# A change to a kernel

A Trainium2 kernel in raw Bass. Each change is traced through the code before it is run; then its result is given, and at the end why.

## The inputs

From the reference program:

~~~python
D_MODEL = 1024
BATCH = 1
SEQ = 1024
DEPTH = 1
DEC_BATCH = 8
DEC_SEQ = 8
PAST_LEN = 4096
PAGE_SIZE = 128
GLA_HEADS = 4
GLA_DV = D_MODEL // (2 * GLA_HEADS)
GLA_DK = GLA_DV // 2
GLA_GATE_RANK = 16
GLA_GATE_NORMALIZER = 16.0
GLA_CHUNK = 64
DIFF_HEADS = 4
DIFF_DV = D_MODEL // (2 * DIFF_HEADS)
DIFF_DH = DIFF_DV // 2
ROPE_THETA = 10000.0
Q_BLOCK = 128
_FF_RAW = -(-8 * D_MODEL // 3)
D_FF = -(-_FF_RAW // 256) * 256
PLE_DIM = 256
EPS = 1e-6
GLA_WIDTH = GLA_HEADS * GLA_DV
DIFF_WIDTH = DIFF_HEADS * DIFF_DV
MIX_WIDTH = GLA_WIDTH + DIFF_WIDTH
IN_SIZES = (GLA_HEADS * GLA_DK, GLA_HEADS * GLA_DK, GLA_WIDTH, GLA_WIDTH, GLA_GATE_RANK,
            DIFF_HEADS * 2 * DIFF_DH, DIFF_HEADS * 2 * DIFF_DH, DIFF_WIDTH)
IN_WIDTH = sum(IN_SIZES)
kernel_name = 'hybrid_gla_diffattn_step'
F32 = jnp.float32
_drawn_inputs = setup_inputs
def setup_inputs(seed: int = 0) -> dict:
    key = jax.random.key(seed)
    ks = iter(jax.random.split(key, 40))
    n_pages = PAST_LEN // PAGE_SIZE
    n_pool = (DEC_BATCH * n_pages * 5) // 4
    def nrm(shape, scale):
        return jax.random.normal(next(ks), shape, F32) * scale
    def gain(shape):
        return 1.0 + 0.05 * jax.random.normal(next(ks), shape, F32)
    perm = jax.random.permutation(next(ks), n_pool)
    page_table = perm[:DEC_BATCH * n_pages].reshape(DEC_BATCH, n_pages).astype(jnp.int32)
    return {
        'x_prompt': nrm((BATCH, SEQ, D_MODEL), 1.0),
        'x_sample': nrm((DEC_BATCH, DEC_SEQ, D_MODEL), 1.0),
        'p_prompt': nrm((DEPTH, BATCH, SEQ, PLE_DIM), 1.0),
        'p_sample': nrm((DEPTH, DEC_BATCH, DEC_SEQ, PLE_DIM), 1.0),
        'cache_k': nrm((DEPTH, n_pool, PAGE_SIZE, DIFF_HEADS, 2, DIFF_DH), 1.0),
        'cache_v': nrm((DEPTH, n_pool, PAGE_SIZE, DIFF_HEADS, DIFF_DV), 1.0),
        'state_gla': nrm((DEPTH, DEC_BATCH, GLA_HEADS, GLA_DK, GLA_DV), 1.0),
        'page_table': page_table,
        'attn_norm_g': gain((DEPTH, D_MODEL)),
        'w_in': nrm((DEPTH, D_MODEL, IN_WIDTH), D_MODEL ** -0.5),
        'w_gk2': nrm((DEPTH, GLA_GATE_RANK, GLA_HEADS * GLA_DK), GLA_GATE_RANK ** -0.5),
        'b_gk': nrm((DEPTH, GLA_HEADS * GLA_DK), 0.1),
        'q_norm_g': gain((DEPTH, DIFF_DH)),
        'k_norm_g': gain((DEPTH, DIFF_DH)),
        'lam_params': nrm((DEPTH, 4, DIFF_DH), 0.1),
        'gla_norm_g': gain((DEPTH, GLA_DV)),
        'diff_norm_g': gain((DEPTH, DIFF_DV)),
        'w_out': nrm((DEPTH, MIX_WIDTH, D_MODEL), MIX_WIDTH ** -0.5),
        'ffn_norm_g': gain((DEPTH, D_MODEL)),
        'w_ffn_gate': nrm((DEPTH, D_MODEL, D_FF), D_MODEL ** -0.5),
        'w_ffn_up': nrm((DEPTH, D_MODEL, D_FF), D_MODEL ** -0.5),
        'w_ffn_down': nrm((DEPTH, D_FF, D_MODEL), D_FF ** -0.5),
        'ple_norm_g': gain((DEPTH, D_MODEL)),
        'w_ple_gate': nrm((DEPTH, D_MODEL, D_MODEL), D_MODEL ** -0.5),
        'w_ple_proj': nrm((DEPTH, PLE_DIM, D_MODEL), PLE_DIM ** -0.5),
    }
def setup_inputs(seed=0):
    import zlib
    import numpy as np
    out = dict(_drawn_inputs(seed))
    spreads = {}
    factors = {'gla_norm_g': 3.152, 'ple_norm_g': 24.559, 'q_norm_g': 3.163, 'diff_norm_g': 3.203}
    for name, (base, spread) in spreads.items():
        noise = np.random.default_rng([zlib.crc32(name.encode()), seed]).standard_normal(out[name].shape)
        drawn = base * np.exp(spread * noise) if base else spread * noise
        out[name] = __import__('jax').numpy.asarray(drawn.astype(out[name].dtype))
    for name, factor in factors.items():
        out[name] = (out[name] * factor).astype(out[name].dtype)
    return out
~~~

## The kernel

This version passes the check below. Parts that the changes do not touch are left out, as marked.

~~~python
import math
from contextlib import ExitStack
import numpy as np
import concourse.bass as bass
from concourse import mybir
F32 = mybir.dt.float32
F32R = mybir.dt.float32r
I32 = mybir.dt.int32
ALU = mybir.AluOpType
ACT = mybir.ActivationFunctionType
AX = mybir.AxisListType
P = 128
D = 1024
NP = 1024
DB, DS = 8, 8
NS = DB * DS
SPAN = 364
T = 3 * SPAN
KT = D // P
# ... lines 20 to 23 left out
PLE = 256
# ... lines 25 to 29 left out
TT = NP // P + 1
# ... lines 31 to 53 left out
    def at(self, name, offset, shape, dtype=F32):
        size = 4 * int(np.prod(shape[1:]))
        offset = -(-offset // 32) * 32
        return self.nc.alloc_sbuf_tensor_at(name, shape, dtype, offset=offset), offset + -(-size // 32) * 32
TB = 4 * T
BASE = 16512
O_CONST = BASE
O_RAW = O_CONST + 6144
O_HL = O_RAW + 2 * 4096
O_RB = O_HL + 3 * 8192
O_XH = O_RB + 2 * TB
O_XL = O_XH + KT * TB
# ... lines 66 to 75 left out
    m.raw, _ = m.at("w_raw", O_RAW, [P, 2, KT, P])
    m.whi, _ = m.at("w_hi", O_HL, [P, 3, KT, P], F32R)
    m.wlo, _ = m.at("w_lo", O_HL + 3 * 4096, [P, 3, KT, P], F32R)
    m.xhi, _ = m.at("x_hi", O_XH, [P, KT, T], F32R)
    m.xlo, _ = m.at("x_lo", O_XL, [P, KT, T], F32R)
    m.x_in, _ = m.at("x_in", O_U, [P, TT, D])
# ... lines 82 to 91 left out
    s0, _ = m.at("stage0", O_RB - 1024, [P, TT, P])
    s1, _ = m.at("stage1", O_RB + 3584, [P, TT, P])
# ... lines 94 to 101 left out
def f32(ap):
    return ap.bitcast(F32)
def spans(ap):
    return ap.rearrange("p (c n) -> p c n", n=SPAN)
def product(pe, out, whi, wlo, xhi, xlo, ks, between=()):
    for n, k in enumerate(ks):
        for w, x in ((whi, xhi), (whi, xlo), (wlo, xhi)):
            for c in range(3):
                ins = pe.matmul(out[:, c, 0:SPAN], w(k), x(k)[:, c * SPAN:c * SPAN + SPAN],
                                start=n == 0 and w is whi and x is xhi, stop=n == len(ks) - 1 and w is wlo)
        if n in dict(between):
            for work in dict(between)[n]:
                work()
    return ins
def input_projection(nc, io, m, ps, scr, sems):
# ... lines 117 to 127 left out
    w_hi = sems("p1_w_hi")
    w_lo = sems("p1_w_lo")
    product_done = sems("p1_product_done")
    evacuated = sems("p1_evacuated")
# ... lines 132 to 149 left out
    dense, misc = ps["dense"], ps["misc"]
# ... lines 151 to 200 left out
    with nc.Block() as block:
        @block.sync
        def _(sp):
# ... lines 204 to 210 left out
            def v_dst(t):
                new, smp = (io["new_v_prompt"], io["new_v_sample"]) if t < 4 else (scr["gv_p"], scr["gv_s"])
# ... lines 213 to 300 left out
        def _(act):
# ... lines 302 to 345 left out
            for s in range(8, 17):
# ... lines 347 to 355 left out
                if s < 16:
# ... lines 357 to 360 left out
                    act.activation(spans(m.f[:, u]), dense[u][:, :, 0:SPAN], ACT.Copy).then_inc(evacuated, 1)
                    act.wait_ge(evacuated, s + 1)
# ... lines 363 to 365 left out
                else:
                    act.activation(spans(m.g[:, 0, :]), dense[0][:, :, 0:SPAN], ACT.Copy).then_inc(evacuated, 1)
# ... lines 368 to 392 left out
            for s in range(17, NT):
                u = s % 2
                act.wait_ge(product_done, s + 1)
                if s == 20:
                    act.wait_ge(roped, 8)
                act.activation(spans(m.g[:, row_of(s), :]), dense[u][:, :, 0:SPAN], ACT.Copy if s < NT - 1 else ACT.Silu
                               ).then_inc(evacuated, 1)
# ... lines 400 to 405 left out
                if s == 23:
                    act.wait_ge(evacuated, 24)
# ... lines 408 to 411 left out
        def _(pe):
# ... lines 413 to 425 left out
            def first_tile():
                pe.wait_ge(w_lo, 1)
# ... lines 428 to 435 left out
                ins.then_inc(product_done, 1)
            def dense_tile(s, u, between=(), first=False):
                pe.wait_ge(w_lo, s + 1)
                if not first:
                    pe.wait_ge(evacuated, s - 1)
                product(pe, dense[u], lambda k: m.whi[:, u, k, :], lambda k: m.wlo[:, u, k, :],
                        lambda k: m.xhi[:, k, :], lambda k: m.xlo[:, k, :], range(KT), between
                        ).then_inc(product_done, 1)
# ... lines 444 to 452 left out
            def v_turn(t, u):
                first, second, third = turn(m.f[:, u], t * 3 + XT, (XT + 3 * u) % 2)
                return [(1, [lambda: pe.wait_ge(evacuated, t + 1), first]), (3, [second]), (5, [third])]
# ... lines 456 to 484 left out
            def gate_input(n):
                pr, c = divmod(n, 3)
                if n == 0:
                    pe.wait_ge(gk2_in, 16)
                    pe.wait_ge(taken, plan["ss", 15] + 3)
                    pe.wait_ge(evacuated, 21)
# ... lines 491 to 498 left out
        def _(dve):
# ... lines 500 to 509 left out
            def lo(s, slot):
                dve.wait_ge(w_hi, s + 1)
                dve.tensor_tensor(m.wlo[:, slot], m.raw[:, slot], f32(m.whi[:, slot]), ALU.subtract
                                  ).then_inc(w_lo, 1)
# ... lines 514 to 631 left out
    m.o_rs, _ = m.at("gla_o_rstd", o, [P, H * NS])
# ... lines 633 to 642 left out
    m.eq, _ = m.at("gla_eq", o, [P, 2, 2, NP + NS])
# ... lines 644 to 646 left out
    m.keep, _ = m.at("gla_keep", o, [P, T])
# ... lines 648 to 698 left out
def gla(nc, io, m, ps, scr, sems):
# ... lines 700 to 710 left out
    dense, misc = ps["dense"], ps["misc"]
# ... lines 712 to 721 left out
    with nc.Block() as block:
# ... lines 723 to 751 left out
        def _(act):
            def copy_kd(c, u):
# ... lines 754 to 756 left out
                act.activation(m.kds[:, u], kd_bank, ACT.Copy).then_inc(s["kd_copied"], 1)
# ... lines 758 to 918 left out
        def _(dve):
# ... lines 920 to 944 left out
            def sample_queries(dst, kind, done):
                for e in range(2):
                    r = slice(DK * e, DK * e + DK)
                    dve.scalar_tensor_tensor(dst[r, e:H:2, :], m.eq[r, :, kind, NP:NP + NS], GLA_SC,
                                             m.g[r, Q_OF:Q_OF + 2, NP:NP + NS], ALU.mult, ALU.mult).then_inc(done, 1)
# ... lines 950 to 1056 left out
NG = NPG // 4
NKV = DB * NG
LAG = NG + 1
# ... lines 1060 to 1069 left out
class Ring:
    SLOTS = 3
    def __init__(self):
# ... lines 1073 to 1079 left out
        for t in range(STEPS):
# ... lines 1081 to 1083 left out
            b, last = divmod(t - LAG - NG, NG)
# ... lines 1085 to 1091 left out
            b, last = divmod(t - NG, NG)
            if last == 0 and 0 <= b < DB:
                use(("new_s", b), "dve")
    def slot(self, key):
# ... lines 1096 to 1101 left out
def load_pages(eng, ids, cache, ring, slot, sem, n):
    for p in range(4):
        page = eng.value_load(ids[0:1, 4 * n + p:4 * n + p + 1], min_val=0, max_val=POOL - 1)
        eng.dma_start(ring[:, slot, p:p + 1, :], cache[bass.ds(page, 1)].rearrange("o t f -> t o f")).then_inc(sem, 16)
# ... lines 1106 to 1112 left out
def attention(nc, io, m, ps, scr, sems):
# ... lines 1114 to 1151 left out
        a, _ = CONST_COLS["neg"]
        a += P if i % 2 == 0 else 0
        return m.consts[:, a:a + 2 * P].rearrange("p (b n) -> p b n", b=2)
    with nc.Block() as block:
# ... lines 1156 to 1203 left out
        def _(act):
# ... lines 1205 to 1218 left out
            def copy_weights(n, q):
# ... lines 1220 to 1224 left out
                act.activation(m.wt[:, a:b], W_BANK[:, 0:b - a], ACT.Copy).then_inc(s["wt_copied"], 1)
# ... lines 1226 to 1231 left out
            def take_keys(t, h):
# ... lines 1233 to 1235 left out
                act.activation(m.kt[:, t % 2, h, :], ring_bank(("keys", t, h)), ACT.Copy).then_inc(d["ring_act"], 1)
# ... lines 1237 to 1253 left out
            def copy_os(b):
                act.wait_ge(d["ring_filled"], ring.filled(("merge", b)))
                act.activation(m.os[:, b, :], ring_bank(("merge", b))[0:32, 0:DV], ACT.Copy).then_inc(d["ring_act"], 1)
# ... lines 1257 to 1571 left out
KH = 4
# ... lines 1573 to 1579 left out
NPROD, NUNIT, NEV = 11, 8, 9
GATE_TILES = FF // P
DOWN_GROUPS = ((0, 4), (8, 4), (16, 3))
DOWN_TILES = [(g, i) for g in range(len(DOWN_GROUPS)) for i in range(KT // 2)]
TILES = GATE_TILES + len(DOWN_TILES)
FIRST_OF = [GATE_TILES + g * (KT // 2) for g in range(len(DOWN_GROUPS))]
# ... lines 1586 to 1588 left out
X_HI_FIRST, X_RAW_FIRST = 12, 4
def half_tiles(t):
    return KH if t < GATE_TILES else DOWN_GROUPS[DOWN_TILES[t - GATE_TILES][0]][1]
def ffn_sems(sems):
    names = ("w_scaled w_hi w_lo s_added product_done p1_copied evacuated h_added g_scaled u_scaled silu_done z_done z_stored "
             "x_raw x_hi x_lo ss_full rb_ln rb_done new_h_hi new_h_lo new_h_sq new_h_sum")
    s = {n: sems("p6_" + n) for n in names.split()}
# ... lines 1596 to 1599 left out
def raw_of(m, t, unit):
    k = half_tiles(t)
    u, a = {A11: (0, 0), A12: (0, k), A21: (1, 0), A22: (1, k)}[unit]
    return m.raw[:, u, a:a + k, :]
# ... lines 1604 to 1612 left out
def unit_hi(act, m, s, t, unit):
    if t:
        act.wait_ge(s["product_done"], NPROD * (t - 1) + UNIT_FREE[unit])
# ... lines 1616 to 1619 left out
    act.activation(m.uhi[unit][:, 0:half_tiles(t), :], unit_source(m, t, unit), ACT.Copy).then_inc(s["w_hi"], 1)
def unit_lo(dve, m, s, t, unit):
    dve.wait_ge(s["w_hi"], NUNIT * t + unit + 1)
    n = half_tiles(t)
    dve.tensor_tensor(m.ulo[unit][:, 0:n, :], unit_source(m, t, unit), f32(m.uhi[unit][:, 0:n, :]), ALU.subtract
                      ).then_inc(s["w_lo"], 1)
def unit_sums(dve, m, s, t):
    for u in range(2):
        wait_raw(dve, s, t, u)
    if t:
        dve.wait_ge(s["w_lo"], NUNIT * t)
    for n, (out, a, b, op) in enumerate(((S1, A21, A22, ALU.add), (S3, A11, A21, ALU.subtract),
                                         (S2, S1, A11, ALU.subtract), (S4, A12, S2, ALU.subtract))):
# ... lines 1633 to 1635 left out
def cols(x, c):
    return x[:, c * SPAN:c * SPAN + SPAN]
def hcols(m, k0, c, n=KH):
    return m.h[:, k0:k0 + n, c * SPAN:c * SPAN + SPAN]
def dense_memory(m):
    m.h, o = m.at("h", O_U, [P, KT, T])
    second = O_U + KT * TB + 32
    m.xr, o = m.at("x_again", second, [P, TT, D])
    m.osqs, _ = m.at("sample_o_sq", O_U, [P, H * DV])
    both, o = m.at("rstd_and_products", O_RB, [P, 2, T])
    m.rb = m.acc = both[:, 0]
    m.p1, m.r, m.r7 = (both[:, 1, n * SPAN:n * SPAN + SPAN] for n in range(3))
    assert o <= O_XH, o
    group = 3 * KH * SPAN * 4
    parts = {}
    for name, dtype in (("", F32R), ("_raw", F32)):
        parts["hi" + name, 0], o = m.at("x_first_hi" + name, second, [P, 3, KH, SPAN], dtype)
        parts["lo" + name, 0], o = m.at("x_first_lo" + name, second + group, [P, 3, KH, SPAN], dtype)
        parts["hi" + name, 1], _ = m.at("x_second_hi" + name, O_XH, [P, 6, KH, SPAN], dtype)
        parts["lo" + name, 1], _ = m.at("x_second_lo" + name, O_XL, [P, 6, KH, SPAN], dtype)
    assert o == second + KT * TB and 2 * group == KT * TB
# ... lines 1657 to 1659 left out
    unit = KH * P * 4
    m.uhi, m.ulo = [], []
    for n, at in enumerate(UNIT_AT):
        start = O_HL + 2 * unit * at if at < 6 else o + 2 * unit * (at - 6)
        m.uhi.append(m.at(f"unit_hi{n}", start, [P, KH, P], F32R)[0])
        m.ulo.append(m.at(f"unit_lo{n}", start + unit, [P, KH, P], F32R)[0])
    m.sraw, o = m.at("unit_sums", o + 4 * unit, [P, 4, KH, P])
    g, o = m.at("ffn_gate", o, [P, T])
    u, o = m.at("ffn_hidden", o, [P, T])
    m.gt7, m.u = g[:, :], u[:, :]
    m.squares = [both[:, 1], g[:, :]]
# ... lines 1671 to 1685 stand in the diff
    return m.squares
H_ORDER = (0, 1, 4, 2, 3, 5, 6, 7)
def last_squares(m):
    return [m.gt7, m.u] * 3 + [m.squares[0], m.gp[:, 0]]
def new_sum(dve, m, s, n):
    dve.wait_ge(s["new_h_sq"], n + 1)
    if n == 0:
        dve.tensor_copy(m.acc[:, :], last_squares(m)[0]).then_inc(s["new_h_sum"], 1)
    else:
        dve.wait_ge(s["new_h_sum"], n)
        dve.tensor_tensor(m.acc[:, :], m.acc[:, :], last_squares(m)[n], ALU.add).then_inc(s["new_h_sum"], 1)
def new_square(act, m, s, n):
    act.activation(last_squares(m)[n], m.h[:, n], ACT.Square).then_inc(s["new_h_sq"], 1)
def new_hi(act, m, s, n):
    n = H_ORDER[n]
    act.activation(m.hhi[:, n], m.h[:, n], ACT.Copy).then_inc(s["new_h_hi"], 1)
def new_lo(dve, m, s, n):
    dve.wait_ge(s["new_h_hi"], n + 1)
    n = H_ORDER[n]
    dve.tensor_tensor(m.hlo[:, n], m.h[:, n], f32(m.hhi[:, n]), ALU.subtract).then_inc(s["new_h_lo"], 1)
# ... lines 1706 to 1716 left out
def rstd_pe(pe, m, ps, s):
    for q in range(3):
        if q == 2:
            pe.wait_ge(s["rb_ln"], 1)
        pe.matmul(ps["misc"][q % 2][:, 0:SPAN], const(m, "ones"), m.acc[:, q * SPAN:q * SPAN + SPAN],
                  start=True, stop=True).then_inc(s["ss_full"], 1)
def rstd_act(act, m, ps, s):
    for q in range(3):
        act.wait_ge(s["ss_full"], q + 1)
        act.activation(m.rb[:, q * SPAN:q * SPAN + SPAN], ps["misc"][q % 2][:, 0:SPAN], ACT.Ln, scale=1.0 / D,
# ... lines 1727 to 1729 left out
def mixer(nc, io, m, ps, scr, sems):
    names = ("w_scaled w_hi w_lo product_done evacuated g_hi g_lo o_sq o_ss o_ln o_rstd o_normed o_turned o_hi "
# ... lines 1732 to 1739 left out
    dense, misc = ps["dense"], ps["misc"]
# ... lines 1741 to 1744 left out
    last = m.a_o[0:NS, TT - 1, :]
    last_ss = m.a_ss[0:NS, TT - 1, :]
    def sync(sp):
        sp.wait_ge(os_stored, 16 * H)
        sp.dma_start(last, scr["os"]).then_inc(os_in, 16)
        for g, (a, b) in enumerate(groups[:2]):
# ... lines 1751 to 1753 left out
        with sp.Fori(0, 3) as i:
            for u in range(2):
                sp.wait_ge(s["w_lo"], 2 * i + (u + 1))
                sp.dma_start(m.raw[:, u], w_dram[:, :, bass.ds(2 * i * P + (2 + u) * P, P)]).then_inc(w_in[u], 16)
        for u, name in enumerate(("w_ffn_gate", "w_ffn_up")):
            sp.wait_ge(s["w_lo"], 7 + u)
            sp.dma_start(m.raw[:, u], io[name].rearrange("o (k p) n -> p (o k) n", p=P)[:, :, 0:P]
                         ).then_inc(ffn_w_in[u], 16)
    def gpsimd(gp):
        def scale(u, gains, done):
            gp.tensor_tensor(m.raw[:, u], m.raw[:, u], gains.unsqueeze(2).broadcast_to([P, KT, P]), ALU.mult
                             ).then_inc(done, 1)
# ... lines 1766 to 1772 left out
    def scalar(act):
        def hi(n, u):
            act.wait_ge(s["w_scaled"], n + 1)
            if not (isinstance(n, int) and n < 2):
                act.wait_ge(s["product_done"], n - 1)
            act.activation(m.whi[:, u], m.raw[:, u], ACT.Copy).then_inc(s["w_hi"], 1)
        def o_hi(j):
            w = tokens_of(j)
            act.wait_ge(s["o_turned"], j + 1)
            act.activation(m.xhi[:, 4:8, j * P:j * P + w], misc[j % 2].rearrange("p (h t) -> p h t", t=P)[:, :, 0:w],
                           ACT.Copy).then_inc(s["o_hi"], 1)
        def take_x(first, end):
            for n in range(first, end, 2):
                k, (c0, cn) = x_steps[n][0], CHUNKS[x_steps[n][1]]
                act.wait_ge(s["x_turned"], n + 1)
                act.activation(m.h[:, k, c0:c0 + cn], misc[0][:, 0:cn], ACT.Copy).then_inc(x_taken[0], 1)
        hi(0, 0)
        for h in range(H):
            act.activation(m.xhi[:, h], m.g[:, 4 + h], ACT.Copy).then_inc(s["g_hi"], 1)
        o_hi(0)
        o_hi(1)
        act.wait_ge(s["o_ss"], 1)
        act.activation(last_ss, last_ss, ACT.Ln, scale=1.0 / DV, bias=m.eps[0:NS, :]).then_inc(s["o_ln"], 1)
        act.wait_ge(s["o_ln"], 1)
        act.activation(last_ss, last_ss, ACT.Exp, scale=-0.5).then_inc(s["o_rstd"], 1)
        for j in range(2, TT):
# ... lines 1799 to 1806 stand in the diff
        for n in range(KT):
            if 4 <= n + 2 < KT:
                hi(n + 2, n % 2)
            if n == KT - 1:
                break
            act.wait_ge(s["evacuated"], n + 1)
            h_square(act, m, s, n, two_squares(m))
            if n < KH:
                act.activation(m.x_first[0][:, 0:2, n, :], spans(m.h[:, n])[:, 0:3:2, :], ACT.Copy).then_inc(f["x_hi"], 1)
            if n == KH:
                act.wait_ge(f["x_raw"], 1)
                act.activation(m.xhi7[X1], m.xlof[X1], ACT.Copy).then_inc(f["x_hi"], 1)
# ... lines 1819 to 1821 left out
    def tensor(pe):
        def turn_o(j):
# ... lines 1824 to 1826 left out
            if j == TT - 1:
# ... lines 1828 to 1832 left out
        def ready(k):
            if k < H:
                pe.wait_ge(s["g_lo"], k + 1)
            elif k == H:
                pe.wait_ge(s["pad_set"], 2)
                pe.wait_ge(s["o_lo"], TT)
        def turn_x(n):
# ... lines 1840 to 1843 left out
            if n < 2:
                pe.wait_ge(s["o_lo"], TT)
# ... lines 1846 to 1851 left out
        def dense_tile(n, u, between=()):
            pe.wait_ge(s["w_lo"], n + 1)
            if not (isinstance(n, int) and n < 2):
                pe.wait_ge(s["evacuated"], n - 1)
            product(pe, dense[u], lambda k: m.whi[:, u, k, :], lambda k: m.wlo[:, u, k, :],
                    lambda k: m.xhi[:, k, :], lambda k: m.xlo[:, k, :], range(KT), between
                    ).then_inc(s["product_done"], 1)
        def turns(first, ks):
            return [(k, [lambda n=n: turn_x(n) for n in (first + 2 * i, first + 2 * i + 1)])
                    for i, k in enumerate(ks)]
# ... lines 1862 to 1870 left out
    def vector(dve):
        def g_lo(h):
            dve.wait_ge(s["g_hi"], h + 1)
            dve.tensor_tensor(m.xlo[:, h], m.g[:, 4 + h], f32(m.xhi[:, h]), ALU.subtract).then_inc(s["g_lo"], 1)
        def o_lo(j):
            w = tokens_of(j)
            dve.wait_ge(s["o_hi"], j + 1)
            dve.tensor_tensor(m.xlo[:, 4:8, j * P:j * P + w],
                              misc[j % 2].rearrange("p (h t) -> p h t", t=P)[:, :, 0:w],
                              f32(m.xhi[:, 4:8, j * P:j * P + w]), ALU.subtract).then_inc(s["o_lo"], 1)
        def lo(n, u):
            dve.wait_ge(s["w_hi"], n + 1)
            dve.tensor_tensor(m.wlo[:, u], m.raw[:, u], f32(m.whi[:, u]), ALU.subtract).then_inc(s["w_lo"], 1)
# ... lines 1884 to 1886 left out
        dve.memset(f32(m.xhi[:, 4:8, NP + NS:T]), 0.0).then_inc(s["pad_set"], 1)
        dve.memset(f32(m.xlo[:, 4:8, NP + NS:T]), 0.0).then_inc(s["pad_set"], 1)
        dve.wait_ge(os_in, 16)
        dve.tensor_tensor(m.osqs[0:NS, :], last, last, ALU.mult).then_inc(s["o_sq"], 1)
# ... lines 1891 to 1896 left out
        v = last.rearrange("p (h v) -> p h v", v=DV)
        dve.tensor_tensor(v, v, last_ss.unsqueeze(2).broadcast_to([NS, H, DV]), ALU.mult).then_inc(s["o_normed"], 1)
        for j in range(4, TT):
            o_lo(j)
        lo(1, 1)
        dve.memset(m.h[:, :, NP + NS:T], 0.0).then_inc(s["pad_set"], 1)
        dve.wait_ge(s["pad_set"], 3)
        def take_x(first, end):
            for n in range(first, end, 2):
                k, (c0, cn) = x_steps[n][0], CHUNKS[x_steps[n][1]]
                dve.wait_ge(s["x_turned"], n + 1)
                dve.tensor_copy(m.h[:, k, c0:c0 + cn], misc[1][:, 0:cn]).then_inc(x_taken[1], 1)
            dve.wait_ge(x_taken[0], end // 2)
            dve.wait_ge(x_taken[1], end // 2)
        def evac(n):
# ... lines 1912 to 1921 stand in the diff
        def first_lo(n):
            dve.wait_ge(f["x_hi"], n + 1)
            dve.tensor_tensor(m.x_first[1][:, 0:2, n, :], spans(m.h[:, n])[:, 0:3:2, :],
                              f32(m.x_first[0][:, 0:2, n, :]), ALU.subtract).then_inc(f["x_lo"], 1)
        first_lo(0)
        first_lo(1)
        for n in range(2, KT):
# ... lines 1929 to 1933 left out
            if n < KH:
                first_lo(n)
            if n == KH - 1:
                dve.wait_ge(s["evacuated"], KH)
                dve.tensor_tensor(m.xlof[X1], hcols(m, 0, 1), hcols(m, 0, 0), ALU.subtract).then_inc(f["x_raw"], 1)
            if n == KH:
                dve.wait_ge(f["x_hi"], KH + 1)
                dve.tensor_tensor(m.xlo7[X1], m.xlof[X1], f32(m.xhi7[X1]), ALU.subtract).then_inc(f["x_lo"], 1)
# ... lines 1942 to 1947 left out
def ffn(nc, io, m, ps, scr, sems):
# ... lines 1949 to 1954 left out
    bank = [ps["all"][:, b, 0:SPAN] for b in range(8)]
# ... lines 1956 to 1959 left out
    last = TILES - 1
    before_group = [t - 1 for t in FIRST_OF]
    def epoch(t):
        return FIRST_OF.index(t)
    def x_hi_count(e, slot):
        return X_HI_FIRST + 9 * e + X_HI_B[slot]
    def x_lo_count(e, slot):
        return X_HI_FIRST + 9 * e + X_LO_B[slot]
# ... lines 1968 to 1970 left out
    def sync(sp):
        def load(t, u):
            sp.wait_ge(s["s_added"], 4 * t)
            sp.wait_ge(s["w_lo"], NUNIT * (t - 1) + (A12 if u == 0 else A22) + 1)
            if t < GATE_TILES:
                sp.dma_start(m.raw[:, u], columns[u][:, :, t * P:t * P + P]).then_inc(w_in[u], 16)
            elif t < TILES:
# ... lines 1978 to 1980 left out
                sp.dma_start(m.raw[:, u, 0:2 * k, :], w_down[:, f0:f0 + 2 * k, c:c + P]).then_inc(w_in[u], 16)
            else:
                sp.dma_start(m.raw[:, u], w_ple[:, :, u * P:u * P + P]).then_inc(ple_w_in[u], 16)
# ... lines 1984 to 1986 left out
        def load_x(n, dst, t, free, half, c):
            f0, k = DOWN_GROUPS[epoch(t + 1)]
            sp.wait_ge(s["product_done"], NPROD * t + free)
# ... lines 1990 to 1993 left out
        for t in range(TILES):
            new = t in before_group
# ... lines 1996 to 2023 left out
    def scalar(act):
        def x_hi(slot, source, n=KH):
            act.activation(m.xhi7[slot][:, 0:n, :], source, ACT.Copy).then_inc(s["x_hi"], 1)
        def x_hi_sum(slot, raw):
            act.wait_ge(s["x_raw"], raw)
            x_hi(slot, m.xlof[slot])
        def z_hi(t, slot):
# ... lines 2031 to 2034 left out
            raw = {B13: 1, B21: 3, X3: 1, X2: 2, X1: 3, X4: 4}.get(slot)
            if raw is not None:
                act.wait_ge(s["x_raw"], X_RAW_FIRST + 4 * e + raw)
            x_hi(slot, m.xlof[slot][:, 0:k, :], k)
        def copy_p1(t):
            act.wait_ge(s["product_done"], NPROD * t + 1)
            if t:
                act.wait_ge(s["evacuated"], NEV * (t - 1) + 4)
            act.activation(m.p1, bank[0], ACT.Copy).then_inc(s["p1_copied"], 1)
# ... lines 2044 to 2046 left out
        def square(n):
            t = FIRST_OF[-1] + n // 2
            act.wait_ge(s["evacuated"], NEV * (t + 1))
            act.wait_ge(s["h_added"], 3 * (t + 1 - GATE_TILES))
            if 2 <= n < 6:
                act.wait_ge(s["new_h_sum"], n - 1)
# ... lines 2053 to 2057 left out
        act.activation(m.xhi7[B23][:, KH - 1:KH, :], hcols(m, KT - 1, 2, 1), ACT.Copy).then_inc(s["x_hi"], 1)
# ... lines 2059 to 2069 left out
        for t in range(TILES):
            new, first = t in before_group, t in FIRST_OF
# ... lines 2072 to 2098 left out
        for n in range(6):
            act.wait_ge(s["product_done"], NPROD * last + (5, 5, 5, 9, 9, 9)[n])
            new_hi(act, m, s, n)
            if n >= 3 and n < 5:
                act.wait_ge(ple_w_scaled, n - 2)
                act.activation(m.whi[:, n - 3], m.raw[:, n - 3], ACT.Copy).then_inc(ple_w_hi, 1)
    def tensor(pe):
        pe.wait_ge(mixer_done, KT - 1)
        def tile(t):
            k, ev = half_tiles(t), NEV * (t - 1)
            for n, (unit, slot, b, start) in enumerate(PRODUCTS):
                if n == 0 or unit != PRODUCTS[n - 1][0]:
                    pe.wait_ge(s["w_lo"], NUNIT * t + unit + 1)
                free = {0: 2, 4: 3, 6: 5, 7: 4, 8: 7, 9: 8, 10: 9}.get(n)
                if t and free:
                    pe.wait_ge(s["evacuated"], ev + free)
                if t == 0:
                    if n == 4:
                        pe.wait_ge(mixer_done, KT)
                    pe.wait_ge(s["x_lo"], X_HI_A.get(slot, 5))
                    if n == 9:
                        pe.wait_ge(s["rb_ln"], 3)
                if t in FIRST_OF:
                    pe.wait_ge(s["x_lo"], x_lo_count(epoch(t), slot))
# ... lines 2123 to 2129 left out
                ins.then_inc(s["product_done"], 1)
# ... lines 2131 to 2135 left out
    def vector(dve):
        def x_lo(slot, source, hi_count, n=KH):
# ... lines 2138 to 2140 left out
        def x_raw(slot, a, b, op, n=KH):
            dve.tensor_tensor(m.xlof[slot][:, 0:n, :], a, b, op).then_inc(s["x_raw"], 1)
        def z_raw(t, slot):
            e, n = epoch(t), half_tiles(t)
            raw = X_RAW_FIRST + 4 * e
            done = NPROD * (t - 1)
            first, second = m.xhif[B21][:, 0:n, :], m.xhif[B13][:, 0:n, :]
            b11, b21 = m.xlof[B11][:, 0:n, :], m.xlof[B21][:, 0:n, :]
            if slot == X3:
                dve.wait_ge(x_in[2], 16 * (e + 1))
                dve.wait_ge(x_in[4], 16 * (e + 1))
                dve.wait_ge(s["product_done"], done + 7)
                x_raw(X3, second, first, ALU.subtract, n)
            elif slot == X2:
                dve.wait_ge(x_in[0], 16 * (e + 1))
                dve.wait_ge(s["x_raw"], raw + 1)
                dve.wait_ge(s["product_done"], done + 8)
                x_raw(X2, m.xlof[X3][:, 0:n, :], b11, ALU.add, n)
            elif slot == X1:
                dve.wait_ge(s["product_done"], done + 9)
                x_raw(X1, first, b11, ALU.subtract, n)
            else:
                dve.wait_ge(x_in[1], 16 * (e + 1))
                dve.wait_ge(s["x_raw"], raw + 2)
                dve.wait_ge(s["product_done"], done + 10)
# ... lines 2166 to 2172 left out
        def evacuate(t, product, count, out, a, b, op):
            dve.wait_ge(s["product_done"], NPROD * t + product + 1)
            if count:
                dve.wait_ge(s["evacuated"], NEV * t + count)
            dve.tensor_tensor(out, a, b, op).then_inc(s["evacuated"], 1)
# ... lines 2178 to 2199 left out
        def common(t):
            dve.wait_ge(s["p1_copied"], t + 1)
            if t:
                dve.wait_ge(s["evacuated"], NEV * t)
            if t > GATE_TILES:
                dve.wait_ge(s["h_added"], 3 * (t - GATE_TILES))
# ... lines 2206 to 2208 left out
        def bottom_right(t):
# ... lines 2210 to 2212 left out
            else:
# ... lines 2214 to 2216 left out
                dve.wait_ge(s["evacuated"], NEV * t + 6)
                dve.tensor_tensor(h, h, m.r7, ALU.add).then_inc(s["h_added"], 1)
        def bottom_left(t):
            if t < GATE_TILES:
                evacuate(t, 9, 0, cols(m.u, 0), m.r7, bank[6], ALU.subtract)
                dve.wait_ge(s["evacuated"], NEV * t + 8)
                u = m.u[:, 0:2 * SPAN]
                dve.tensor_tensor(u, u, m.rb[:, 0:2 * SPAN], ALU.mult).then_inc(s["u_scaled"], 1)
            else:
                h = cols(m.h[:, pair_of(t)[1]], 0)
                dve.wait_ge(s["h_added"], 3 * (t - GATE_TILES) + 1)
                evacuate(t, 9, 0, m.r7, m.r7, bank[6], ALU.subtract)
                dve.wait_ge(s["evacuated"], NEV * t + 8)
                dve.tensor_tensor(h, h, m.r7, ALU.add).then_inc(s["h_added"], 1)
        def top_right(t):
            if t < GATE_TILES:
                g = cols(m.gt7, 1)
                evacuate(t, 10, 7, g, m.r, bank[7], ALU.add)
                dve.wait_ge(s["evacuated"], NEV * t + 9)
                dve.tensor_tensor(g, g, cols(m.rb, 1), ALU.mult).then_inc(s["g_scaled"], 1)
            else:
                h = cols(m.h[:, pair_of(t)[0]], 1)
                evacuate(t, 10, 7, h, h, bank[7], ALU.add)
                dve.wait_ge(s["evacuated"], NEV * t + 9)
                dve.tensor_tensor(h, h, m.r, ALU.add).then_inc(s["h_added"], 1)
# ... lines 2242 to 2246 left out
        x_lo(B23, hcols(m, KH, 2, KH - 1), X_HI_A[B23] - 1, KH - 1)
        dve.wait_ge(s["x_hi"], X_HI_A[B23])
        dve.tensor_tensor(m.xlo7[B23][:, KH - 1:KH, :], hcols(m, KT - 1, 2, 1), f32(m.xhi7[B23][:, KH - 1:KH, :]),
                          ALU.subtract).then_inc(s["x_lo"], 1)
        x_raw(X3, hcols(m, 4, 1), hcols(m, 0, 1), ALU.subtract)
# ... lines 2252 to 2258 left out
        x_raw(X4, m.xlof[X2], hcols(m, 4, 0), ALU.subtract)
# ... lines 2260 to 2266 left out
        for t in range(TILES):
            new, first = t in before_group, t in FIRST_OF
# ... lines 2269 to 2288 left out
            if first:
# ... lines 2290 to 2295 left out
                if t == GATE_TILES:
                    hidden(t - 1)
                unit_sums(dve, m, s, t + 1)
                unit_lo(dve, m, s, t + 1, S3)
                bottom_right(t)
                bottom_left(t)
# ... lines 2302 to 2308 stand in the diff
                unit_sums(dve, m, s, t + 1)
                unit_lo(dve, m, s, t + 1, A11)
                unit_lo(dve, m, s, t + 1, A12)
            third_of_second(t)
            if t == last:
                for n in (0, 1):
                    dve.wait_ge(s["product_done"], NPROD * t + 6)
# ... lines 2316 to 2318 left out
                dve.wait_ge(s["product_done"], NPROD * t + 8)
                new_lo(dve, m, s, 2)
                bottom_right(t)
                for n in (3, 4):
                    dve.wait_ge(s["product_done"], NPROD * t + 9)
                    new_lo(dve, m, s, n)
                bottom_left(t)
                dve.wait_ge(s["product_done"], NPROD * t + 10)
                dve.wait_ge(ple_w_hi, 1)
                dve.tensor_tensor(m.wlo[:, 0], m.raw[:, 0], f32(m.whi[:, 0]), ALU.subtract).then_inc(ple_w_lo, 1)
                new_lo(dve, m, s, 5)
                break
            if t < last:
                unit_lo(dve, m, s, t + 1, A21)
            if new:
# ... lines 2334 to 2342 left out
            if t < last:
# ... lines 2344 to 2346 left out
            if t < last:
                unit_lo(dve, m, s, t + 1, S2)
            bottom_right(t)
            if t < last:
                unit_lo(dve, m, s, t + 1, S1)
            bottom_left(t)
            if t < last:
                unit_lo(dve, m, s, t + 1, A22)
        top_right(last)
        dve.wait_ge(ple_w_hi, 2)
        dve.tensor_tensor(m.wlo[:, 1], m.raw[:, 1], f32(m.whi[:, 1]), ALU.subtract).then_inc(ple_w_lo, 1)
    return sync, gpsimd, scalar, tensor, vector
def embedding(nc, io, m, ps, scr, sems):
# ... lines 2360 to 2366 stand in the diff
    dense, misc = ps["dense"], ps["misc"]
    ident = const(m, "ident")
    thirds = [(0, 3), (3, 6), (6, 9)]
    PT = 6
    def p_bank(n):
        width = 4 * P if n < 4 else NS
        return ps["all"][:, (5, 3, 4, 6, 7, 7)[n], (n == 5) * NS:(n == 5) * NS + width]
    w_gate = io["w_ple_gate"].rearrange("o (k p) n -> p (o k) n", p=P)
# ... lines 2375 to 2381 stand in the diff
                     ).then_inc(s["p_in"], 16)
        for f in range(2):
            sp.wait_ge(s["w_lo"], f + 1)
            sp.dma_start(m.raw[:, f], w_proj[:, f, :].rearrange("p (n c) -> p n c", c=P)).then_inc(w_in[f], 16)
        def load(n, u):
            sp.wait_ge(s["w_lo"], n + 1)
            sp.dma_start(m.raw[:, u], w_gate[:, :, bass.ds(n * P, P)]).then_inc(w_in[u], 16)
        def store(n, u):
            sp.wait_ge(s["taken"], n * 3 + (PT + 3))
            sp.dma_start(io["y_prompt"].rearrange("o (j p) d -> p (o j) d", p=P)[:, :, bass.ds(n * P, P)],
                         m.ys[:, u, 0:TT - 1, :]).then_inc(stored[u], 16)
            sp.dma_start(io["y_sample"].rearrange("b s d -> (b s) d")[:, bass.ds(n * P, P)], m.ys[0:NS, u, TT - 1, :]
# ... lines 2394 to 2405 left out
    def gpsimd(gp):
        def scale(n, u):
            gp.wait_ge(w_in[u], n * 16 + 48)
            gp.tensor_tensor(m.raw[:, u], m.raw[:, u], gain(m, "ple").unsqueeze(2).broadcast_to([P, KT, P]),
# ... lines 2410 to 2413 left out
    def scalar(act):
        def hi(n, u):
# ... lines 2416 to 2418 left out
            act.activation(m.whi[:, u], m.raw[:, u], ACT.Copy).then_inc(s["w_hi"], 1)
        act.wait_ge(done["evacuated"], NEV * TILES)
        act.wait_ge(done["h_added"], 3 * (TILES - GATE_TILES))
        for n in (6, 7):
            new_hi(act, m, new, n)
        act.preload_act_table_set("natural_log_exp_and_others")
        for n in range(PT):
            c0, cn = CHUNKS[n // 2]
            act.wait_ge(s["filled"], n + 1 if n < 4 else PT)
            act.activation(m.phi[:, n % 2, c0:c0 + cn], p_bank(n), ACT.Copy).then_inc(s["p_hi"], 1)
        for n in (6, 7):
# ... lines 2430 to 2436 stand in the diff
            act.activation(m.gt, m.gt, ACT.Sigmoid).then_inc(s["sigmoid_done"], 1)
        with act.Fori(0, 3) as i:
            for u in range(2):
                hi(2 * i + (2 + u), u)
                sigmoid(2 * i + u)
        sigmoid(6)
        sigmoid(7)
    def tensor(pe):
        def turn_p(n):
            if n == 0:
                pe.wait_ge(s["p_in"], 32)
            pe.wait_ge(done["evacuated"], NEV * (TILES - 1) + (3, 5, 7, 8, 9, 9)[n])
            for j in ((0, 1, 2, 3), (4, 5, 6, 7), (8,))[n // 2]:
                w = tokens_of(j)
                ins = pe.transpose(p_bank(n)[:, j % 4 * P:j % 4 * P + w],
                                   m.p_in[0:w, j, n % 2 * P:n % 2 * P + P], ident[0:w, 0:w])
            ins.then_inc(s["filled"], 1)
        def turn(n, u):
# ... lines 2455 to 2461 left out
            parts = [lambda q=q, a=a, b=b: third(q, a, b) for q, (a, b) in enumerate(thirds)]
            return [(3, [lambda: pe.wait_ge(s["y_done"], n + 1), parts[0]]), (5, [parts[1]]), (6, [parts[2]])]
        def tile(n, u, between=()):
            pe.wait_ge(s["w_lo"], n + 1 if n < 2 else n + 3)
            if n:
                pe.wait_ge(s["gate_scaled"], n)
            product(pe, dense[0], lambda k: m.whi[:, u, k, :], lambda k: m.wlo[:, u, k, :],
                    lambda k: m.hhi[:, k, :], lambda k: m.hlo[:, k, :], H_ORDER if n == 0 else range(KT), between
                    ).then_inc(s["gate_done"], 1)
            if n:
                pe.wait_ge(s["gated"], n)
            else:
                pe.wait_ge(s["taken"], PT)
                pe.wait_ge(new["new_h_sum"], KT)
# ... lines 2476 to 2485 stand in the diff
        tile(0, 0, [(k, [lambda k=k: pe.wait_ge(new["new_h_lo"], k + 2)]) for k in range(KT - 1)])
        for n in range(1, KT):
            tile(n, n % 2, turn(n - 1, 1 - n % 2))
        for _, parts in turn(7, 1):
            for part in parts:
                part()
    def vector(dve):
        def lo(n, u):
            dve.wait_ge(s["w_hi"], n + 1 if isinstance(n, int) and n < 2 else n + 3)
            dve.tensor_tensor(m.wlo[:, u], m.raw[:, u], f32(m.whi[:, u]), ALU.subtract).then_inc(s["w_lo"], 1)
        for n in (6, 7):
            new_lo(dve, m, new, n)
        dve.memset(f32(m.phi[:, :, NP + NS:T]), 0.0).then_inc(s["pad_set"], 1)
        dve.memset(f32(m.plo[:, :, NP + NS:T]), 0.0).then_inc(s["pad_set"], 1)
        for n in range(PT):
            c0, cn = CHUNKS[n // 2]
# ... lines 2502 to 2513 stand in the diff
                dve.wait_ge(stored[u], 32 * uses)
            for q, (a, b) in enumerate(thirds):
                dve.wait_ge(s["filled"], n * 3 + (PT + q + 1))
                full = min(b, TT - 1)
                bank = misc[(u + q) % 2]
                ins = dve.tensor_copy(m.ys[:, u, a:full, :],
                                      bank[:, 0:(full - a) * P].rearrange("p (j c) -> p j c", c=P))
                if b == TT:
                    ins = dve.tensor_copy(m.ys[0:NS, u, b - 1, :], bank[0:NS, 2 * P:3 * P])
                ins.then_inc(s["taken"], 1)
        def scaled(n):
# ... lines 2525 to 2527 left out
            dve.tensor_tensor(spans(m.gt), dense[0][:, :, 0:SPAN], spans(m.rb[:, :]), ALU.mult
                              ).then_inc(s["gate_scaled"], 1)
        def result(n, u):
# ... lines 2531 to 2534 left out
            dve.tensor_tensor(spans(m.gp[:, u]), spans(m.gt), dense[1][:, :, 0:SPAN], ALU.mult
# ... lines 2536 to 2610 left out
def step_program(nc, io):
    with ExitStack() as stack:
# ... lines 2613 to 2619 left out
        scr = {name: nc.dram_tensor(f"scratch_{name}", shape, F32, kind="Internal").ap()
# ... lines 2621 to 2647 left out
def kernel(**inputs):
# ... lines 2649 to 2665 left out
    for name, v in host.items():
        arrays[f"in_{name}"] = np.ascontiguousarray(v)
        io[name] = nc.dram_tensor(f"in_{name}", v.shape, mybir.dt.from_np(v.dtype), kind="ExternalInput").ap()
    for name, shape, _ in _OUTS:
        io[name] = nc.dram_tensor(f"out_{name}", shape, F32, kind="ExternalOutput").ap()
# ... lines 2671 to 2673 left out
~~~

## The check

Each version is built for the chip and then run in the instruction-level simulator with its race detector on. The run must end, and the outputs must be finite and agree with the reference within bounds. A version can fail by a data race, a semaphore race, a deadlock, NaN or inf, wrong values, a read of memory that it has not written, or a refusal by the build. The simulator fills memory that was never written with NaN and refuses most reads of bytes that still belong to an earlier tile.

## Change 1, to the kernel above

~~~diff
--- before.py
+++ after.py
@@ -1671,15 +1671,18 @@
     assert o <= END, o
     m.hhi, o = m.at("h_hi", second, [P, KT, T], F32R)
     m.hlo, _ = m.at("h_lo", O_XL, [P, KT, T], F32R)
-    m.phi, o = m.at("p_hi", O_XH, [P, 2, T], F32R)
+    slot = KH * SPAN * 4
+    m.p_in, o = m.at("p_in", O_XH, [P, TT, PLE])
+    m.pwlo, _ = m.at("w_proj_lo", O_XH, [P, 2, KT, P], F32R)
+    assert o <= O_XH + 2 * slot, o
+    m.phi, o = m.at("p_hi", O_XH + 2 * slot, [P, 2, T], F32R)
+    assert o <= O_XH + 4 * slot, o
     m.plo, o = m.at("p_lo", o, [P, 2, T], F32R)
-    m.pwhi, o = m.at("w_proj_hi", o, [P, 2, KT, P], F32R)
-    m.pwlo, o = m.at("w_proj_lo", o, [P, 2, KT, P], F32R)
-    assert o <= O_XL, o
+    assert o <= O_XH + 5 * slot, o
     o = second + KT * TB + 32
     three, o = m.at("ple_gate_and_y", o, [P, 3, T])
     m.gt, m.gp = three[:, 0], three[:, 1:3]
-    m.p_in, _ = m.at("p_in", o, [P, TT, PLE])
+    m.pwhi = [m.at(f"w_proj_hi{f}", O_HL + at * 4096, [P, KT, P], F32R)[0] for f, at in enumerate((2, 5))]
     m.ys, o = m.at("y_stage", o, [P, 2, TT, P])
     assert o <= END, o
 def two_squares(m):
@@ -1799,8 +1802,9 @@
             o_hi(j)
         hi(1, 1)
         act.wait_ge(s["g_lo"], H)
-        take_x(0, 16)
+        take_x(0, 4)
         hi(2, 0)
+        take_x(4, 16)
         take_x(16, 24)
         hi(3, 1)
         act.wait_ge(s["x_turned"], 24)
@@ -1912,10 +1916,11 @@
             dve.wait_ge(s["product_done"], n + 1)
             dve.tensor_tensor(spans(m.h[:, n]), spans(m.h[:, n]), dense[n % 2][:, :, 0:SPAN], ALU.add
                               ).then_inc(s["evacuated"], 1)
-        take_x(1, 16)
+        take_x(1, 4)
         evac(0)
+        take_x(5, 6)
         lo(2, 0)
-        take_x(17, 24)
+        take_x(7, 24)
         evac(1)
         lo(3, 1)
         h_sum(dve, m, s, 0, two_squares(m))
@@ -2302,7 +2307,7 @@
                 for unit in (S2, S1, A22):
                     unit_lo(dve, m, s, t + 1, unit)
                 continue
-            if FIRST_OF[-1] < t:
+            if FIRST_OF[-1] < t < last:
                 for n in pair_of(t - 1):
                     new_sum(dve, m, s, n)
             if t < last:
@@ -2360,7 +2365,7 @@
     names = ("w_scaled w_hi w_lo p_in p_hi pad_set filled taken gate_done proj_done gate_scaled sigmoid_done "
              "gated y_done ss_full rb_ln rb_done")
     s = {n: sems("p7_" + n) for n in names.split()}
-    done = {n: sems("p6_" + n) for n in ("evacuated", "h_added", "w_lo")}
+    done = {n: sems("p6_" + n) for n in ("evacuated", "h_added", "w_lo", "product_done")}
     new = {"new_" + n: sems("p6_new_" + n) for n in ("h_sq", "h_sum", "h_hi", "h_lo")}
     w_in = [sems(f"p7_w_in{u}") for u in range(2)]
     stored = [sems(f"p7_stored{u}") for u in range(2)]
@@ -2375,7 +2380,7 @@
     w_proj = io["w_ple_proj"].rearrange("o (f p) n -> p (o f) n", p=P)
     def sync(sp):
         sp.wait_ge(done["w_lo"], NUNIT * TILES)
-        sp.wait_ge(new["new_h_sum"], 6)
+        sp.wait_ge(done["product_done"], NPROD * (TILES - 1) + 6)
         sp.dma_start(m.p_in[:, 0:TT - 1, :], io["p_prompt"].rearrange("a b (j p) d -> p (a b j) d", p=P)
                      ).then_inc(s["p_in"], 16)
         sp.dma_start(m.p_in[0:NS, TT - 1, :], io["p_sample"].rearrange("a b s d -> (a b s) d")
@@ -2430,7 +2435,7 @@
             new_square(act, m, new, n)
         for f in range(2):
             act.wait_ge(w_in[f], 32)
-            act.activation(m.pwhi[:, f], m.raw[:, f], ACT.Copy).then_inc(s["w_hi"], 1)
+            act.activation(m.pwhi[f][:, :, :], m.raw[:, f], ACT.Copy).then_inc(s["w_hi"], 1)
         rstd_act(act, m, ps, s)
         def sigmoid(n):
             act.wait_ge(s["gate_scaled"], n + 1)
@@ -2476,10 +2481,8 @@
                 rstd_pe(pe, m, ps, s)
                 pe.wait_ge(s["pad_set"], 2)
                 pe.wait_ge(s["w_lo"], 4)
-            product(pe, dense[1], lambda k: proj(m.pwhi, n, k), lambda k: proj(m.pwlo, n, k),
+            product(pe, dense[1], lambda k: m.pwhi[k][:, n, :], lambda k: m.pwlo[:, k, n, :],
                     lambda k: m.phi[:, k, :], lambda k: m.plo[:, k, :], range(2)).then_inc(s["proj_done"], 1)
-        def proj(w, n, k):
-            return w[:, k, n, :]
         for n in range(PT):
             turn_p(n)
         pe.wait_ge(new["new_h_lo"], 1)
@@ -2502,12 +2505,12 @@
             dve.wait_ge(s["p_hi"], n + 1 if n < 4 else PT)
             dve.tensor_tensor(m.plo[:, n % 2, c0:c0 + cn], p_bank(n), f32(m.phi[:, n % 2, c0:c0 + cn]),
                               ALU.subtract).then_inc(s["taken"], 1)
-        for n in (6, 7):
+        for n in range(4, KT):
             new_sum(dve, m, new, n)
         dve.wait_ge(new["new_h_sum"], KT)
         for f in range(2):
             dve.wait_ge(s["w_hi"], f + 3)
-            dve.tensor_tensor(m.pwlo[:, f], m.raw[:, f], f32(m.pwhi[:, f]), ALU.subtract).then_inc(s["w_lo"], 1)
+            dve.tensor_tensor(m.pwlo[:, f], m.raw[:, f], f32(m.pwhi[f][:, :, :]), ALU.subtract).then_inc(s["w_lo"], 1)
         dve.wait_ge(s["rb_done"], 1)
         def stage(n, u, uses=None):
             if uses is not None:
~~~

### Trace

1. Hunks in order.
- `dense_memory`: `p_in` and `w_proj_lo` move to `O_XH`, `p_hi` to `O_XH + 2 * slot`, `p_lo` follows it. `pwhi` becomes two tensors at `O_HL + 8192` and `O_HL + 20480`. `ys` keeps its place.
- Mixer scalar: `hi(2, 0)` moves between `take_x(0, 4)` and `take_x(4, 16)`.
- Mixer vector: order becomes take 1,3; `evac(0)`; take 5; `lo(2, 0)`; take 7..23; `evac(1)`.
- FFN vector: at `t == last`, `new_sum` no longer runs.
- Embedding: `done` gains `product_done`; the `p_in` load waits for it instead of `new_h_sum` 6.
- `pwhi[f]` indexing in scalar, tensor and vector; `proj` is removed.
- Embedding vector: `new_sum` runs for 4..7.

2. Space. T = 1092, TB = 4368, `slot` = 4·364·4 = 5824, and KT·TB = 34944 = 6 slots. `p_in` is 9·256·4 = 9216 bytes. `pwlo` is 8192; both are below 11648, and the first assert, which tests the end of `p_in`, holds. `phi` runs 11648..20384, under 23296. `plo` runs 20384..29120, exactly 5·5824, so the `<=` holds. Every term from `BASE` on is a multiple of 32, so no rounding breaks the equality. `pwhi[f]` is 8·128·4 = 4096 bytes, which fits its 4096-byte cell.

3. Does the `p_in` load overwrite live X operands? `x_second_hi` has six slots at `O_XH`; `p_in` covers slots 0 and 1. The load waits for `NPROD * (TILES - 1) + 6`. The last tile's DVE code writes `hlo[0]` and `hlo[1]` at `O_XL` bytes 0..8736, parts of lo slots 0 and 1, after that same count. Each product reads hi and lo of one slot, and `product_done` rises on its last instruction. Lo slots 0 and 1 being dead at 6 makes the matching hi slots dead too, provided both lists use the same numbering; that mapping is left out. PE matmuls complete in program order, so the count is a true completion.

4. Are `phi` and `plo` (slots 2 to 4) written too early? ACT starts `p_hi` after `done["evacuated"]` reaches `NEV * TILES`. The DVE pad memsets follow `top_right(last)`, which waits for product 11. All products have then completed.

5. `pwlo` overlays `p_in`. The transposes read `p_in` and raise `filled`; ACT waits for `filled` `PT` before its last `p_hi`; DVE waits for `p_hi` `PT` before its last `plo`, and writes `pwlo` only later. The order is transitive. The columns of `p_in` for the 64 sample rows are read only as `0:w`, so nothing unwritten is read.

6. `pwhi` cells are 2 and 5 of `O_HL`. In `whi`/`wlo` terms these are `whi[:, 2]` and `wlo[:, 2]`. The embedding tiles use u = 0, 1 only, cells 0, 1, 3, 4. In FFN terms the cells hold unit hi/lo pairs, read by PE in the last tile; ACT writes them after all evacuations. The matmul operand `m.pwhi[k][:, n, :]` is F32R [128, 128] in SBUF, as is `m.pwlo[:, k, n, :]`. The subtraction reads `pwhi[f]` after `w_hi` `f + 3`, as before.

7. Do squares 4 and 5 survive until the late sums? They lie in `gt7` and `u`. After the unit area, `ffn_gate` starts 16384 bytes past the units' base (two cells of 4096 plus 8192 of sums). `gp[:, 0]`, written by square 7, ends near 8768, since that base is `second + KT * TB`. `ys` overlaps `gt7` and `u`, which is why the old `p_in` there needed `new_h_sum` 6. Now `p_in` is elsewhere, and `ys` is written in `stage`, after `rb_done`, hence after all sums. Square 6 goes to `both[:, 1]`, apart from `acc`, after all `h_added`.

8. Does any waiter need sums 5 and 6 earlier? `square(n)` waits `n - 1` for 2 <= n < 6, so at most 4. Sums 1..4 come at t = FIRST+1 and FIRST+2, both still below `last`. PE waits for `KT` after its first gate product. Late `new_sum(4)` waits for `new_h_sq` 5 and sum 4, both raised. PE's first tile needs `new_h_lo`, which precedes the sums on DVE, so no cycle is made.

9. Mixer, data of `evac(0)`. It adds into all of `h[:, 0]`. If `x_steps` is ordered by k with three chunks each, steps 0, 1, 2 fill it. `take_x(1, 4)` takes 1 and 3, then waits both `x_taken` at 2, covering steps 0..3. The order of `x_steps` is left out. The old code finished `evac(0)` after only 16 steps, which excludes an order with all the last chunks at the end.

10. Mixer, cycle question. ACT now blocks in `hi(2, 0)` on `product_done` 1 having taken only 0 and 2; DVE blocks in `evac(0)` having taken 1 and 3. With two misc banks, `turn_x(6)` would need ACT's step 4. So tile 0 may hold turns 0..5 at most. The tile calls (1862 to 1870) are left out. Bounds: `product` uses `dict(between)`, one entry per k, and `ready(k)` probably needs entries for k up to 4, which leaves about four keys, at most 8 turns. A tile 0 with 8 turns would hang; one with 4 or 6 would not. The old code put `lo(2, 0)` before takes 17..23, which fits turns 16 and up standing in tile 2, so tile 0 need not carry many. This stays open, and is the main risk.

11. After tile 0: ACT runs `hi(2, 0)`, needing `w_scaled` 3, whose raw load needs `w_lo` 1, already raised. Then it takes 4. DVE runs `evac(0)`, takes 5, waits both counts at 3 (ACT's step 4 meets it), then `lo(2, 0)` on `w_hi` 3. Turn 7 needs DVE's 5, turn 9 needs 7; DVE reaches 7 after `lo(2, 0)`, which needs no turn after 5. The last trip `take_x(7, 24)` takes 7..23 and waits both at 12, before `evac(1)`. Tile 2 needs `w_lo` 3 and `evacuated` 1, both given. No cycle here.

12. Does early `hi(2, 0)` race? It writes `whi[:, 0]` after `product_done` 1, and `raw[:, 0]` is reloaded only after `w_lo` 3. ACT's later takes write other k rows of `h` than `evac(0)` touches, under the k-major order. The `misc` turns are still guarded by `x_turned` and `x_taken`.

13. Weighing. The memory moves close on printed waits, except for the omitted slot map. The riskiest new access is the `p_in` load into `O_XH`, closed by `sp.wait_ge(done["product_done"], NPROD * (TILES - 1) + 6)`. The possible fault is a deadlock if tile 0 carries more than six turns; the split at exactly 4 and 6 fits a smaller number. The forecast is a pass, with deadlock as the leading alternative.

Verdict before the run: it passes the check (chance of passing: 76 in 100).

### Result

The version passed the check. It also gave the right result on a Trainium2 chip.

## Why change 1 passed

A near version read memory that it had not written, or went out of bounds:

~~~text
RuntimeError: Attempt to read data for sbuf tensor w_proj_hi_164 (id: 121) accessed memory that's potentially conflicting with
  - y_stage_165 (line 57, 
~~~

From that version to this one:

~~~diff
--- before.py
+++ after.py
@@ -1683,5 +1683,5 @@
     three, o = m.at("ple_gate_and_y", o, [P, 3, T])
     m.gt, m.gp = three[:, 0], three[:, 1:3]
-    m.pwhi, _ = m.at("w_proj_hi", o, [P, 2, KT, P], F32R)
+    m.pwhi = [m.at(f"w_proj_hi{f}", O_HL + at * 4096, [P, KT, P], F32R)[0] for f, at in enumerate((2, 5))]
     m.ys, o = m.at("y_stage", o, [P, 2, TT, P])
     assert o <= END, o
@@ -2436,7 +2436,5 @@
         for f in range(2):
             act.wait_ge(w_in[f], 32)
-            if f == 0:
-                act.wait_ge(new["new_h_sum"], 6)
-            act.activation(m.pwhi[:, f], m.raw[:, f], ACT.Copy).then_inc(s["w_hi"], 1)
+            act.activation(m.pwhi[f][:, :, :], m.raw[:, f], ACT.Copy).then_inc(s["w_hi"], 1)
         rstd_act(act, m, ps, s)
         def sigmoid(n):
@@ -2484,8 +2482,6 @@
                 pe.wait_ge(s["pad_set"], 2)
                 pe.wait_ge(s["w_lo"], 4)
-            product(pe, dense[1], lambda k: proj(m.pwhi, n, k), lambda k: proj(m.pwlo, n, k),
+            product(pe, dense[1], lambda k: m.pwhi[k][:, n, :], lambda k: m.pwlo[:, k, n, :],
                     lambda k: m.phi[:, k, :], lambda k: m.plo[:, k, :], range(2)).then_inc(s["proj_done"], 1)
-        def proj(w, n, k):
-            return w[:, k, n, :]
         for n in range(PT):
             turn_p(n)
@@ -2515,5 +2511,5 @@
         for f in range(2):
             dve.wait_ge(s["w_hi"], f + 3)
-            dve.tensor_tensor(m.pwlo[:, f], m.raw[:, f], f32(m.pwhi[:, f]), ALU.subtract).then_inc(s["w_lo"], 1)
+            dve.tensor_tensor(m.pwlo[:, f], m.raw[:, f], f32(m.pwhi[f][:, :, :]), ALU.subtract).then_inc(s["w_lo"], 1)
         dve.wait_ge(s["rb_done"], 1)
         def stage(n, u, uses=None):
~~~

The place that could most easily break is the new home of `w_proj_hi`. It is written once, and `product(pe, dense[1], lambda k: m.pwhi[k][:, n, :], ...)` then reads it for every n from 0 to 7. `y_stage` is filled while those reads continue: `turn(n - 1, 1 - n % 2)` runs inside each tile's gate product, and `stage` copies the results into `m.ys`.

The near version placed `m.pwhi` at `o` and discarded the returned end, so `m.ys` began at the same byte. The 8192 bytes of `w_proj_hi` lay wholly under the 9216 of `y_stage`. Its message names exactly these two tensors. The refused read is likely a projection product with n of 1 or more, after a `stage` copy.

Here `O_HL + at * 4096` with `(2, 5)` gives offsets 8192 and 20480, which are `whi[:, 2]` and `wlo[:, 2]`. Embedding tiles use only u = 0 and 1. The FFN's products from those cells are over before the write, because ACT first waits for `NEV * TILES` evacuations.

The deciding rule comes from the message and the code: bytes read until the last tile may not share space with a buffer rewritten in each tile. The late sums stay safe because `ys` is written only after `rb_done`.

The trace in hindsight. Step 6 decided it: it places `pwhi` in cells 2 and 5, apart from the embedding tiles' cells 0, 1, 3 and 4, and after the FFN's reads. The trace did not compare `pwhi` with `ys`, the overlap that broke the near version, and step 13 ranked the `p_in` load as riskier. Steps 3, 9, 10, 11 and 12 rest partly on left-out lines: the slot map, `x_steps` and the tile calls. Step 10's "at most 8 turns" is a guess. The pass settles its open deadlock: tile 0 does not need ACT's step 4. It also supports, in the simulator, the order of `x_steps` and the slot numbering.

To carry over. When a change moves a constant operand that every tile reads, list each buffer written between its first and last read and compare byte ranges. Look hard at any placement whose returned end is discarded before the next buffer is placed.
